# Staging-buffer rotation for the activation tiles loaded at the start of the fused projection phase

A Trainium2 kernel in raw Bass, reviewed for correctness before it was run.

## The reference

~~~python
import jax, jax.numpy as jnp
from jax import lax
import numpy as np
D_MODEL = 1024
BATCH = 1
SEQ = 1024
DEPTH = 1
N_META = 16
EPS = 1e-6
MLA_HEADS = 8
MLA_NOPE = 64
MLA_ROPE = 32
MLA_V = 64
Q_LORA = 384
KV_LORA = 256
ROPE_BASE = 10000.0
Q_BLOCK = 128
MLA_WIDTH = MLA_HEADS * MLA_V
HG_HEADS = 4
HG_DK = 128
HG_DV = 128
HG_CHUNK = 64
HG_FWIDTH = HG_HEADS * HG_DK
HG_WIDTH = HG_HEADS * HG_DV
N_GROUPS = 8
EXPERTS_PER_GROUP = 8
N_EXPERTS = N_GROUPS * EXPERTS_PER_GROUP
TOP_K = 2
D_EXPERT = 256
MOE_BLOCK = 128
IN_SIZES = (Q_LORA, KV_LORA, MLA_ROPE, HG_FWIDTH, HG_FWIDTH, HG_WIDTH, HG_WIDTH, D_MODEL, D_MODEL)
D_IN = sum(IN_SIZES)
kernel_name = 'hybrid_mla_hgrn2_hiermoe_block'
def rmsnorm(x, g):
    x32 = x.astype(jnp.float32)
    y = x32 * lax.rsqrt(jnp.mean(x32 * x32, axis=-1, keepdims=True) + EPS)
    return (y * g.astype(jnp.float32)).astype(x.dtype)
def rope_tables(L):
    inv = ROPE_BASE ** (-jnp.arange(0, MLA_ROPE, 2, dtype=jnp.float32) / MLA_ROPE)
    ang = jnp.arange(L, dtype=jnp.float32)[:, None] * inv[None, :]
    return jnp.cos(ang), jnp.sin(ang)
def apply_rope(x, cos, sin):
    x1, x2 = jnp.split(x.astype(jnp.float32), 2, axis=-1)
    return jnp.concatenate([x1 * cos - x2 * sin, x2 * cos + x1 * sin], axis=-1).astype(x.dtype)
def mla_branch(c_q, c_kv, k_pe, q_norm, w_uq, kv_norm, w_ukv, cos, sin):
    B, L, _ = c_q.shape
    q = (rmsnorm(c_q, q_norm) @ w_uq).reshape(B, L, MLA_HEADS, MLA_NOPE + MLA_ROPE)
    q_nope, q_pe = q[..., :MLA_NOPE], q[..., MLA_NOPE:]
    q_pe = apply_rope(q_pe, cos[:, None, :], sin[:, None, :])
    kv = (rmsnorm(c_kv, kv_norm) @ w_ukv).reshape(B, L, MLA_HEADS, MLA_NOPE + MLA_V)
    k_nope, v = kv[..., :MLA_NOPE], kv[..., MLA_NOPE:]
    k_pe = apply_rope(k_pe, cos, sin)
    k_idx = jnp.arange(L)
    scale = (MLA_NOPE + MLA_ROPE) ** -0.5
    def attend(qn, qp, q_idx):
        s = jnp.einsum('bqhd,bkhd->bhqk', qn, k_nope) + jnp.einsum('bqhd,bkd->bhqk', qp, k_pe)
        s = s.astype(jnp.float32) * scale
        s = jnp.where(k_idx[None, :] <= q_idx[:, None], s, -jnp.inf)
        p = jax.nn.softmax(s, axis=-1).astype(v.dtype)
        return jnp.einsum('bhqk,bkhd->bqhd', p, v)
    o_meta = attend(q_nope[:, :N_META], q_pe[:, :N_META], k_idx[:N_META])
    n_blk = (L - N_META) // Q_BLOCK
    def to_blocks(t):
        return jnp.moveaxis(t[:, N_META:].reshape(B, n_blk, Q_BLOCK, *t.shape[2:]), 1, 0)
    idx_blocks = jnp.arange(N_META, L).reshape(n_blk, Q_BLOCK)
    o_blocks = lax.map(lambda a: attend(*a), (to_blocks(q_nope), to_blocks(q_pe), idx_blocks))
    o_real = jnp.moveaxis(o_blocks, 0, 1).reshape(B, L - N_META, MLA_HEADS, MLA_V)
    return jnp.concatenate([o_meta, o_real], axis=1).reshape(B, L, MLA_WIDTH)
def hgrn2_branch(q_raw, f_raw, i_raw, g_raw, lb, hg_norm):
    B, L, _ = q_raw.shape
    f32 = jnp.float32
    f = lb.astype(f32) + (1.0 - lb.astype(f32)) * jax.nn.sigmoid(f_raw.astype(f32))
    log_f = jnp.log(f)
    k = 1.0 - f
    q = jax.nn.silu(q_raw.astype(f32))
    v = i_raw.astype(f32)
    pad = HG_CHUNK - N_META
    n_c = (L + pad) // HG_CHUNK
    def heads(t, d):
        t = t.reshape(B, L, HG_HEADS, d).transpose(0, 2, 1, 3)
        t = jnp.pad(t, ((0, 0), (0, 0), (pad, 0), (0, 0)))
        return jnp.moveaxis(t.reshape(B, HG_HEADS, n_c, HG_CHUNK, d), 2, 0)
    qc, kc, vc, lfc = heads(q, HG_DK), heads(k, HG_DK), heads(v, HG_DV), heads(log_f, HG_DK)
    causal = jnp.tril(jnp.ones((HG_CHUNK, HG_CHUNK), dtype=bool))
    def chunk_step(S, inp):
        q_c, k_c, v_c, lf_c = inp
        b = jnp.cumsum(lf_c, axis=2)
        o_inter = jnp.einsum('bhtk,bhkv->bhtv', q_c * jnp.exp(b), S)
        rel = b[:, :, :, None, :] - b[:, :, None, :, :]
        decay = jnp.exp(jnp.where(causal[:, :, None], rel, -jnp.inf))
        A = jnp.einsum('bhtk,bhsk,bhtsk->bhts', q_c, k_c, decay)
        o_c = o_inter + jnp.einsum('bhts,bhsv->bhtv', A, v_c)
        b_end = b[:, :, -1:, :]
        S_new = jnp.exp(b_end[:, :, 0, :, None]) * S + jnp.einsum(
            'bhsk,bhsv->bhkv', k_c * jnp.exp(b_end - b), v_c)
        return S_new, o_c
    S0 = jnp.zeros((B, HG_HEADS, HG_DK, HG_DV), f32)
    _, o = lax.scan(chunk_step, S0, (qc, kc, vc, lfc))
    o = jnp.moveaxis(o, 0, 2).reshape(B, HG_HEADS, n_c * HG_CHUNK, HG_DV)[:, :, pad:]
    o = o.transpose(0, 2, 1, 3)
    o = o * lax.rsqrt(jnp.mean(o * o, axis=-1, keepdims=True) + EPS)
    o = o.reshape(B, L, HG_WIDTH) * hg_norm.astype(f32) * jax.nn.silu(g_raw.astype(f32))
    return o.astype(q_raw.dtype)
def hier_moe(xf, w_group, b_group, w_route, b_route, w1, w3, w2):
    N, D = xf.shape
    g_logits = (xf @ w_group + b_group).astype(jnp.float32)
    p_group = jax.nn.softmax(g_logits, axis=-1)
    g_sel = jnp.argmax(g_logits, axis=-1)
    p_sel = jnp.take_along_axis(p_group, g_sel[:, None], axis=-1)
    e_logits = (xf @ w_route + b_route).astype(jnp.float32).reshape(N, N_GROUPS, EXPERTS_PER_GROUP)
    e_in_group = jnp.take_along_axis(e_logits, g_sel[:, None, None], axis=1)[:, 0]
    top_val, top_idx = lax.top_k(e_in_group, TOP_K)
    gate = (p_sel * jax.nn.softmax(top_val, axis=-1)).astype(xf.dtype)
    expert = g_sel[:, None] * EXPERTS_PER_GROUP + top_idx
    A = N * TOP_K
    flat_e = expert.reshape(A)
    flat_tok = jnp.broadcast_to(jnp.arange(N, dtype=jnp.int32)[:, None], (N, TOP_K)).reshape(A)
    flat_w = gate.reshape(A)
    order = jnp.argsort(flat_e)
    e_sorted = flat_e[order]
    counts = jnp.bincount(flat_e, length=N_EXPERTS)
    start = jnp.cumsum(counts) - counts
    padded = (counts + MOE_BLOCK - 1) // MOE_BLOCK * MOE_BLOCK
    p_end = jnp.cumsum(padded)
    p_start = p_end - padded
    dest = p_start[e_sorted] + (jnp.arange(A) - start[e_sorted])
    n_blocks = -(-A // MOE_BLOCK) + N_EXPERTS
    R = n_blocks * MOE_BLOCK
    buf_tok = jnp.full((R,), N, dtype=jnp.int32).at[dest].set(flat_tok[order])
    buf_w = jnp.zeros((R,), xf.dtype).at[dest].set(flat_w[order])
    blk_expert = jnp.minimum(
        jnp.searchsorted(p_end, jnp.arange(n_blocks) * MOE_BLOCK, side='right'), N_EXPERTS - 1)
    x_pad = jnp.concatenate([xf, jnp.zeros((1, D), xf.dtype)], axis=0)
    def expert_block(args):
        tok, e = args
        xb = x_pad[tok]
        hdn = jax.nn.silu(xb @ w1[e]) * (xb @ w3[e])
        return hdn @ w2[e]
    y = lax.map(expert_block, (buf_tok.reshape(n_blocks, MOE_BLOCK), blk_expert))
    y = y.reshape(R, D) * buf_w[:, None]
    return jnp.zeros((N + 1, D), xf.dtype).at[buf_tok].add(y)[:N]
def setup_inputs(seed: int = 0) -> dict:
    key = jax.random.key(seed)
    ks = jax.random.split(key, 24)
    f32 = jnp.float32
    def nrm(k, shape, scale):
        return jax.random.normal(k, shape, f32) * scale
    def gain(k, shape):
        return 1.0 + 0.02 * jax.random.normal(k, shape, f32)
    return {
        'x': nrm(ks[0], (BATCH, SEQ, D_MODEL), 1.0),
        'meta_tokens': nrm(ks[1], (N_META, D_MODEL), 1.0),
        'attn_norm': gain(ks[2], (DEPTH, D_MODEL)),
        'w_in': nrm(ks[3], (DEPTH, D_MODEL, D_IN), D_MODEL ** -0.5),
        'q_norm': gain(ks[4], (DEPTH, Q_LORA)),
        'w_uq': nrm(ks[5], (DEPTH, Q_LORA, MLA_HEADS * (MLA_NOPE + MLA_ROPE)), Q_LORA ** -0.5),
        'kv_norm': gain(ks[6], (DEPTH, KV_LORA)),
        'w_ukv': nrm(ks[7], (DEPTH, KV_LORA, MLA_HEADS * (MLA_NOPE + MLA_V)), KV_LORA ** -0.5),
        'lb_table': nrm(ks[8], (DEPTH + 1, HG_FWIDTH), 0.5),
        'hg_norm': gain(ks[9], (DEPTH, HG_WIDTH)),
        'w_br_mla': nrm(ks[10], (DEPTH, MLA_WIDTH, D_MODEL), MLA_WIDTH ** -0.5),
        'w_br_hgrn': nrm(ks[11], (DEPTH, HG_WIDTH, D_MODEL), HG_WIDTH ** -0.5),
        'b_gate': nrm(ks[12], (DEPTH, 2, D_MODEL), 0.02),
        'w_out': nrm(ks[13], (DEPTH, D_MODEL, D_MODEL), D_MODEL ** -0.5),
        'ffn_norm': gain(ks[14], (DEPTH, D_MODEL)),
        'w_group': nrm(ks[15], (DEPTH, D_MODEL, N_GROUPS), D_MODEL ** -0.5),
        'b_group': nrm(ks[16], (DEPTH, N_GROUPS), 0.01),
        'w_route': nrm(ks[17], (DEPTH, D_MODEL, N_EXPERTS), D_MODEL ** -0.5),
        'b_route': nrm(ks[18], (DEPTH, N_EXPERTS), 0.01),
        'w1': nrm(ks[19], (DEPTH, N_EXPERTS, D_MODEL, D_EXPERT), D_MODEL ** -0.5),
        'w3': nrm(ks[20], (DEPTH, N_EXPERTS, D_MODEL, D_EXPERT), D_MODEL ** -0.5),
        'w2': nrm(ks[21], (DEPTH, N_EXPERTS, D_EXPERT, D_MODEL), D_EXPERT ** -0.5),
        'final_norm': gain(ks[22], (D_MODEL,)),
    }
def reference(x, meta_tokens, attn_norm, w_in, q_norm, w_uq, kv_norm, w_ukv, lb_table, hg_norm,
              w_br_mla, w_br_hgrn, b_gate, w_out, ffn_norm, w_group, b_group, w_route, b_route,
              w1, w3, w2, final_norm):
    B, S, D = x.shape
    L = S + N_META
    h = jnp.concatenate([jnp.broadcast_to(meta_tokens[None].astype(x.dtype), (B, N_META, D)), x], axis=1)
    cos, sin = rope_tables(L)
    lbs = jnp.cumsum(jax.nn.softmax(lb_table.astype(jnp.float32), axis=0), axis=0)
    split_idx = [int(c) for c in np.cumsum(IN_SIZES)[:-1]]
    for l in range(DEPTH):
        u = rmsnorm(h, attn_norm[l])
        proj = u @ w_in[l]
        c_q, c_kv, k_pe, hq, hf, hi, hg, gm, gh = jnp.split(proj, split_idx, axis=-1)
        o_mla = mla_branch(c_q, c_kv, k_pe, q_norm[l], w_uq[l], kv_norm[l], w_ukv[l], cos, sin)
        o_hg = hgrn2_branch(hq, hf, hi, hg, lbs[l], hg_norm[l])
        gate_m = jax.nn.sigmoid(gm + b_gate[l, 0])
        gate_h = jax.nn.sigmoid(gh + b_gate[l, 1])
        merged = gate_m * (o_mla @ w_br_mla[l]) + gate_h * (o_hg @ w_br_hgrn[l])
        h = h + merged @ w_out[l]
        u = rmsnorm(h, ffn_norm[l])
        h = h + hier_moe(u.reshape(B * L, D), w_group[l], b_group[l], w_route[l], b_route[l],
                         w1[l], w3[l], w2[l]).reshape(B, L, D)
    return rmsnorm(h, final_norm)[:, N_META:]
_drawn_inputs = setup_inputs
def setup_inputs(seed=0):
    import zlib
    import numpy as np
    out = dict(_drawn_inputs(seed))
    spreads = {}
    factors = {'attn_norm': 3.287,
     'q_norm': 8.0,
     'kv_norm': 8.0,
     'hg_norm': 15.547,
     'b_gate': 6.649,
     'b_group': 36.88,
     'b_route': 39.944,
     'final_norm': 7.975,
     'ffn_norm': 8.0,
     'w_group': 2.729,
     'w_route': 2.915,
     'w1': 2.715}
    for name, (base, spread) in spreads.items():
        noise = np.random.default_rng([zlib.crc32(name.encode()), seed]).standard_normal(out[name].shape)
        drawn = base * np.exp(spread * noise) if base else spread * noise
        out[name] = __import__('jax').numpy.asarray(drawn.astype(out[name].dtype))
    for name, factor in factors.items():
        out[name] = (out[name] * factor).astype(out[name].dtype)
    return out
~~~

## The kernel before

This version failed with a data race:

~~~text
RaceCondition: Single-core race (core 0)
WRITE(h_kd) without proper synchronization with prior op WRITE(h_kd) that updates h_x_in3 to 32, but this WRITE only waited on h_x_in3 >= 16. Both are SDMA packets (numbered per (queue, engine) ring, over the whole run, in the order their producers registered them): prior is packets on HWDGE queue of SP (qSPDynamicHW) engines 0,1,2,3,4,5,6,7,8,9,10,11,12,13,14,15 (#11 on engine 0); current is packets on HWDGE queue of SP (qSPDynamicHW) engines 0,1,2,3,4,5,6,7,8,9,10,11,12,13,14,15 (#12 on engine 0): the two DMAs spray these bytes over their engines differently (or the simulator does not know w [cut]
Prior Instruction I-67 :  SP DMACopy wait:S[h_u_ok]>=4 out=[dt.float32@h_kd_set:[[1040, 16], [1, 1024]]] in=[dt.float32@in_meta_tokens_set:[[1024, 16], [1, 1024]]] queue=qSPDynamicHW mode=Copy oob_is_err=True cce_op=AluOpType.bypass single_packet=False ant_dge_precooked=True  update:S[h_x_in3]+=16
Current Instruction I-69 :  SP DMACopy wait:S[h_u_ok]>=5 out=[dt.float32@h_kd_set:[[1040, 128], [1, 1024]]] in=[dt.float32@in_x_set+917504:[[1024, 128], [1, 1024]]] queue=qSPDynamicHW mode=Copy oob_is_err=True cce_op=AluOpType.bypass single_packet=False ant_dge_precooked=True  update:S[h_x_in3]+=16
~~~

Parts that the change does not touch are left out, as marked.

~~~python
from contextlib import ExitStack
import numpy as np
import concourse.bass as bass
from concourse import mybir
F32 = mybir.dt.float32
F32R = mybir.dt.float32r
I32 = mybir.dt.int32
U32 = mybir.dt.uint32
ACT = mybir.ActivationFunctionType
ALU = mybir.AluOpType
AX = mybir.AxisListType
P = 128
D = 1024
DK = D // P
SEQ = 1024
TT = SEQ // P
META = 16
NT = SEQ + META
EPS = 1e-6
QL, KVL, ROPE = 384, 256, 32
NOPE, VD, HEADS = 64, 64, 8
QH = NOPE + ROPE
HG = 4
CH = 32
SCALE = QH ** -0.5
C_CQ, C_CKV = 0, QL
C_KPE = QL + KVL
C_HQ = C_KPE + ROPE
C_HF = C_HQ + 512
C_HI = C_HF + 512
C_HG = C_HI + 512
C_GM = C_HG + 512
GROUPS, PER_GROUP, EXPERTS, DE = 8, 8, 64, 256
ROWS = 4
SLOTS = 1024
CAP = 64
NBUF = 4
AHEAD = 3
SKIP = 4096.0
PIECES = [(0, 512), (512, 512), (SEQ, META)]
THIRDS = [(0, 352), (352, 352), (704, NT - 704)]
LATENT_BANKS = (0, 3)
SWAP = [(i + ROPE // 2) % ROPE for i in range(ROPE)]
class Steps:
    def __init__(self, eng, sem):
        self.eng, self.sem, self.base, self.k = eng, sem, 0, 0
    def mark(self, ins):
        ins.then_inc(self.sem, 1)
        self.k += 1
    def link(self, ins):
        self.mark(ins)
        self.eng.wait_ge(self.sem, self.base + self.k)
    def now(self):
        return self.base + self.k
    def enter(self, i, per):
        self.outer, self.per = self.base + self.k, per
        self.base, self.k = self.outer + i * per, 0
    def leave(self, n):
        assert self.k == self.per, (self.k, self.per)
        self.base, self.k = self.outer + n * self.per, 0
class Ctx:
    def __init__(self, a, out):
        self.x, self.meta_tokens, self.attn_norm, self.w_in = a["x"], a["meta_tokens"], a["attn_norm"], a["w_in"]
        self.q_norm, self.w_uq, self.kv_norm, self.w_ukv = a["q_norm"], a["w_uq"], a["kv_norm"], a["w_ukv"]
        self.lb_table, self.hg_norm, self.b_gate = a["lb_table"], a["hg_norm"], a["b_gate"]
        self.w_br_mla, self.w_br_hgrn, self.w_out = a["w_br_mla"], a["w_br_hgrn"], a["w_out"]
        self.ffn_norm, self.w_group, self.b_group = a["ffn_norm"], a["w_group"], a["b_group"]
        self.w_route, self.b_route, self.final_norm = a["w_route"], a["b_route"], a["final_norm"]
        self.w1, self.w3, self.w2 = a["w1"], a["w3"], a["w2"]
        self.rope_cos, self.rope_sin = a["rope_cos"], a["rope_sin"]
        self.out = out
def semaphores(nc, phase):
    made = []
    def clear():
        nc.clear_and_free_semaphores(made)
        nc.all_engine_barrier()
    phase.callback(clear)
    def sem(name):
        made.append(nc.alloc_semaphore(name=name))
        return made[-1]
    return sem
def wait(eng, sem, value):
    if not isinstance(value, int) or value > 0:
        eng.wait_ge(sem, value)
def settle(eng, g):
    eng.sem_inc(g.settled, 1)
def mm3(pe, out, lh, ll, rh, rl, start, stop):
    pe.matmul(out, lh, rh, start=start, stop=False)
    pe.matmul(out, lh, rl, start=False, stop=False)
    return pe.matmul(out, ll, rh, start=False, stop=stop)
def phase_project(nc, g):
    NCH = SEQ // CH
    NB = 2 * DK
    with ExitStack() as ph:
        sb = lambda n, s, d=F32: ph.enter_context(nc.sbuf_tensor(n, s, d))
        sem = semaphores(nc, ph)
        w = [sb(f"h_w{b}", [P, DK, P]) for b in range(2)]
        wh = [sb(f"h_wh{b}", [P, DK, P], F32R) for b in range(2)]
        wl = [sb(f"h_wl{b}", [P, DK, P], F32R) for b in range(2)]
        lb_raw, lb, oml, hgain = sb("h_lb_raw", [P, 2, HG]), sb("h_lb", [P, HG]), sb("h_oml", [P, HG]), sb("h_hgain", [P, HG])
        lbd = sb("h_lbd", [P, HG])
        bias = sb("h_bias", [P, NB])
        reset = sb("h_reset", [P, NT])
        causal = sb("h_causal", [P, P])
        f, k, lf, bb, d1 = sb("h_f", [P, NT]), sb("h_k", [P, NT]), sb("h_lf", [P, NT]), sb("h_b", [P, NT]), sb("h_d1", [P, SEQ])
        qs, ks, qd, kd = sb("h_qs", [P, SEQ]), sb("h_ks", [P, SEQ]), sb("h_qd", [P, SEQ]), sb("h_kd", [P, NT])
        q, vt = sb("h_q", [P, SEQ]), sb("h_vt", [P, NT])
        gt = [sb(f"h_gt{b}", [P, SEQ]) for b in range(2)]
        ot = sb("h_ot", [P, TT, P])
        dec = sb("h_dec", [P, NCH])
        v = sb("h_v", [P, TT + 1, P])
        kdn, kdm, at = sb("h_kdn", [P, P]), sb("h_kdm", [META, P]), sb("h_at", [P, P])
        S = sb("h_S", [P, 8, P])
        ss, junk = sb("h_ss", [P, TT]), sb("h_junk", [P, P])
        st = sb("h_st", [P, 2, TT + 1])
        on = vt[:, 0:SEQ]
        sg = [f[:, 0:SEQ], bb[:, 0:SEQ]]
        x = [qs[:, :], ks[:, :], qd[:, :], kd[:, 0:SEQ]]
        u = [q[:, :], vt[:, 0:SEQ]]
        square, gain = d1[:, :], gt[0][:, :]
        x_in = [sem(f"h_x_in{b}") for b in range(4)]
        gain_in, meta_in, cst_in, bias_in = sem("h_gain_in"), sem("h_meta_in"), sem("h_cst_in"), sem("h_bias_in")
        sum_ok, root_ok, u_ok, u_tr, uh_ok, ul_ok = (sem("h_sum_ok"), sem("h_root_ok"), sem("h_u_ok"), sem("h_u_tr"),
                                                     sem("h_uh_ok"), sem("h_ul_ok"))
        consts, cst, lb_ok, dv = sem("h_consts"), sem("h_cst"), sem("h_lb_ok"), sem("h_dv")
        w_in = [sem(f"h_w_in{b}") for b in range(2)]
        wh_ok, wl_ok, mm = sem("h_wh_ok"), sem("h_wl_ok"), sem("h_mm")
        sig_f, f_ok, lf_ok, b_ok, vt_ok, sig_q, q_ok, sig_g, g_ok = (
            sem("h_sig_f"), sem("h_f_ok"), sem("h_lf_ok"), sem("h_b_ok"), sem("h_vt_ok"), sem("h_sig_q"), sem("h_q_ok"),
            sem("h_sig_g"), sem("h_g_ok"))
        e_ok, m_ok, vtr, v_ok, ktr, kdn_ok, s0_mm, s0_ok = (
            sem("h_e_ok"), sem("h_m_ok"), sem("h_vtr"), sem("h_v_ok"), sem("h_ktr"), sem("h_kdn_ok"), sem("h_s0_mm"),
            sem("h_s0_ok"))
        a_mm, a_ok, kv_mm, s_ok, o_mm, o_ok, sq_ok, rt_ok, os_ok = (
            sem("h_a_mm"), sem("h_a_ok"), sem("h_kv_mm"), sem("h_s_ok"), sem("h_o_mm"), sem("h_o_ok"), sem("h_sq_ok"),
            sem("h_rt_ok"), sem("h_os_ok"))
        otr, on_ok, hi_ok, lo_ok, sg_ok = sem("h_otr"), sem("h_on_ok"), sem("h_hi_ok"), sem("h_lo_ok"), sem("h_sg_ok")
        sg_out = [sem(f"h_sg_out{b}") for b in range(2)]
        block = ph.enter_context(nc.Block())
        w_src = g.w_in[0].rearrange("(p j) n -> p j n", j=DK)
        bank = lambda i, a=0, n=512, rows=P: g.ps[0:rows, i * 512 + a:i * 512 + a + n]
        chunked = lambda t: t[:, 0:SEQ].rearrange("p (c t) -> p c t", t=CH)
        REAL, FULL = [(0, 512), (512, 512)], THIRDS
        RB, TB, AB, OB, ZB = 3, 4, 5, 6, 7
        KVB = lambda c: 4 + c
        JOBS = [(kind, r) for r in range(HG) for kind in "fiqg"] + [("s", n) for n in range(NB)] + [("c", 0), ("c", 1)]
        COL = {"f": C_HF, "i": C_HI, "q": C_HQ, "g": C_HG, "s": C_GM, "c": C_CQ}
        cols_of = lambda J: FULL if JOBS[J][0] in "fi" else REAL
        at_piece = [sum(len(cols_of(m)) for m in range(J)) for J in range(len(JOBS) + 1)]
        PER_BLOCK = 20
        ORDER = [0, 1, 2, 3, 4, 5, 6, TT, 7]
        place = lambda t: (META, SEQ) if t == TT else (P, t * P)
        xbuf = lambda n: 3 if n == 7 else n if n < 4 else n - 4 if n < 7 else n - 5
        STEPS = TT * 4 - 1
        @block.sync
        def _(sp):
            def load_x(n):
                rows, col = place(ORDER[n])
                if rows == META:
                    sp.dma_start(x[xbuf(n)][0:META, :], g.meta_tokens).then_inc(x_in[xbuf(n)], 16)
                else:
                    sp.dma_start(x[xbuf(n)], g.x[0, col:col + P, :]).then_inc(x_in[xbuf(n)], 16)
            def load_w(J):
                kind, r = JOBS[J]
                sp.dma_start(w[J % 2][:, :, :], w_src[:, :, COL[kind] + r * P:COL[kind] + (r + 1) * P]).then_inc(w_in[J % 2], 16)
            load_x(0)
            sp.dma_start(gain, g.attn_norm[0:1, :].to_broadcast([P, D])).then_inc(gain_in, 16)
            load_x(1)
            load_w(0)
            load_x(2)
            load_x(3)
            with nc.allow_non_contiguous_dma(reason="small vectors turned once"):
                sp.dma_start(lb_raw[:, :, :], g.lb_table.rearrange("a (h p) -> p a h", p=P)).then_inc(cst_in, 16)
                sp.dma_start(hgain[:, :], g.hg_norm[0].rearrange("(h p) -> p h", p=P)).then_inc(cst_in, 16)
            for n in range(4, TT + 1):
                sp.wait_ge(u_ok, n - 3)
                load_x(n)
            load_w(1)
            with nc.allow_non_contiguous_dma(reason="a small bias turned once"):
                sp.dma_start(bias[:, :], g.b_gate[0].rearrange("a (j p) -> p (a j)", p=P)).then_inc(bias_in, 16)
            for J in range(2, len(JOBS)):
                sp.wait_ge(wl_ok, J - 1)
                load_w(J)
        @block.gpsimd
        def _(pool):
            pool.memset(g.ident[:, :], 0.0).then_inc(consts, 1)
            pool.memset(g.ones[:, :], 1.0).then_inc(consts, 1)
            pool.memset(g.eps[:, :], EPS).then_inc(consts, 1)
            pool.wait_ge(consts, 3)
            pool.affine_select(out=g.ident[:, :], in_=g.ident[:, :], compare_op=ALU.not_equal, fill=1.0,
                               base=0, pattern=[[-1, P]], channel_multiplier=1).then_inc(consts, 1)
            pool.memset(reset[:, :], 1.0).then_inc(cst, 1)
            pool.memset(at[:, :], 0.0).then_inc(cst, 1)
            pool.wait_ge(cst, 2)
            pool.memset(reset[:, 0:SEQ:CH], 0.0).then_inc(cst, 1)
            pool.memset(reset[:, SEQ:SEQ + 1], 0.0).then_inc(cst, 1)
            cv = causal[:, :].rearrange("p (c t) -> p c t", t=CH)
            ov = g.ones[:, :].rearrange("p (c t) -> p c t", t=CH)
            pool.affine_select(out=cv, in_=ov, compare_op=ALU.is_ge, fill=0.0, base=0,
                               pattern=[[CH, P // CH], [1, CH]], channel_multiplier=-1).then_inc(cst, 1)
            pool.wait_ge(cst, 5)
            pool.affine_select(out=cv, in_=cv, compare_op=ALU.is_ge, fill=0.0, base=0,
                               pattern=[[-CH, P // CH], [0, CH]], channel_multiplier=1).then_inc(cst, 1)
            for n in range(NB):
                pool.wait_ge(sg_ok, 2 * n + 2)
                pool.dma_start(g.gates[n * P:(n + 1) * P, :], sg[n % 2]).then_inc(sg_out[n % 2], 16)
            for b in range(2):
                pool.wait_ge(sg_out[b], 16 * (NB // 2))
        @block.scalar
        def _(act):
            def sums(n):
                rows, _ = place(ORDER[n])
                act.wait_ge(x_in[xbuf(n)], 16 * (sum(xbuf(m) == xbuf(n) for m in range(n)) + 1))
                act.activation(square[0:rows, :], x[xbuf(n)][0:rows, :], ACT.Square,
                               accum_out=st[0:rows, 0, n:n + 1]).then_inc(sum_ok, 1)
                act.wait_ge(sum_ok, n + 1)
                act.activation(st[0:rows, 1, n:n + 1], st[0:rows, 0, n:n + 1], ACT.Sqrt, scale=1.0 / D,
                               bias=g.eps[0:rows, :]).then_inc(root_ok, 1)
            def high_u(n):
                rows, col = place(ORDER[n])
                for y in range(2):
                    act.wait_ge(u_tr, 2 * n + y + 1)
                    src = bank(4 + 2 * (n % 2) + y).rearrange("p (j t) -> p j t", j=4)
                    act.activation(g.uTh[:, 4 * y:4 * y + 4, col:col + rows], src[:, :, 0:rows], ACT.Copy).then_inc(uh_ok, 1)
            def split(J):
                if J >= 2:
                    act.wait_ge(mm, at_piece[J - 1])
                act.wait_ge(w_in[J % 2], 16 * (J // 2) + 16)
                act.activation(wh[J % 2][:, :, :], w[J % 2][:, :, :], ACT.Copy).then_inc(wh_ok, 1)
            def piece(J, n):
                kind, r = JOBS[J]
                c, m = cols_of(J)[n]
                p = at_piece[J] + n
                src = bank(p % 3, 0, m)
                act.wait_ge(mm, p + 1)
                if kind == "f":
                    if r:
                        act.wait_ge(b_ok, 3 * r)
                    act.activation(f[:, c:c + m], src, ACT.Sigmoid).then_inc(sig_f, 1)
                elif kind == "i":
                    if r:
                        act.wait_ge(lo_ok, 2 * r)
                    act.activation(vt[:, c:c + m], src, ACT.Copy).then_inc(vt_ok, 1)
                elif kind == "q":
                    act.activation(q[:, c:c + m], src, ACT.Sigmoid).then_inc(sig_q, 1)
                elif kind == "g":
                    act.activation(gt[r % 2][:, c:c + m], src, ACT.Sigmoid).then_inc(sig_g, 1)
                elif kind == "s":
                    if r >= 2:
                        act.wait_ge(sg_out[r % 2], 16 * (r // 2))
                    act.activation(sg[r % 2][:, c:c + m], src, ACT.Sigmoid, bias=bias[:, r:r + 1]).then_inc(sg_ok, 1)
            def kd_rows(r, t):
                act.wait_ge(ktr, 9 * r + t + 2)
                act.activation(kdn[:, :], bank(TB, 0, P), ACT.Copy).then_inc(kdn_ok, 1)
            def result(r, t):
                act.wait_ge(o_mm, 4 * (TT * r + t) + 4)
                act.activation(ot[:, t, :], bank(OB, 0, P), ACT.Copy).then_inc(o_ok, 1)
            def high_o(r, y):
                act.wait_ge(on_ok, 2 * r + y + 1)
                act.activation(g.ohTh[:, r, y * 512:(y + 1) * 512], on[:, y * 512:(y + 1) * 512], ACT.Copy).then_inc(hi_ok, 1)
            def decays(r):
                act.wait_ge(b_ok, 3 * r + 3)
                act.activation(kd[:, :], lf[:, :], ACT.Exp).then_inc(e_ok, 1)
                act.activation(ks[:, :], d1[:, :], ACT.Exp, scale=-1.0).then_inc(e_ok, 1)
                act.activation(qs[:, :], d1[:, :], ACT.Exp).then_inc(e_ok, 1)
                act.activation(qd[:, :], bb[:, 0:SEQ], ACT.Exp).then_inc(e_ok, 1)
                act.activation(dec[:, :], bb[:, CH - 1:SEQ:CH], ACT.Exp).then_inc(e_ok, 1)
            def values(r):
                for y in range(2):
                    act.wait_ge(vtr, 3 * r + y + 1)
                    act.activation(v[:, 4 * y:4 * y + 4, :], bank((RB, ZB)[y]).rearrange("p (t c) -> p t c", t=4),
                                   ACT.Copy).then_inc(v_ok, 1)
                act.wait_ge(vtr, 3 * r + 3)
                act.activation(v[0:META, TT, :], bank(AB, 0, P, META), ACT.Copy).then_inc(v_ok, 1)
            act.wait_ge(consts, 4)
            sums(0)
            sums(1)
            split(0)
            high_u(0)
            for n in range(1, TT + 1):
                if n + 1 <= TT:
                    sums(n + 1)
                high_u(n)
            act.wait_ge(dv, 1)
            act.activation(lb[:, :], lbd[:, :], ACT.Sigmoid).then_inc(lb_ok, 1)
            act.wait_ge(bias_in, 16)
            for B in range(HG + 1):
                r = B - 1
                for s in range(PER_BLOCK):
                    J = 4 * B + (0 if s < 6 else 1 if s < 12 else 2 if s < 16 else 3) if B < HG else 16 + s // 4
                    if s == 0 and r >= 0:
                        act.wait_ge(ktr, 9 * r + 1)
                        act.activation(kdm[:, :], bank(TB, 0, P, META), ACT.Copy).then_inc(kdn_ok, 1)
                        kd_rows(r, 0)
                        act.wait_ge(s0_mm, r + 1)
                        act.activation(S[:, 0, :], bank(ZB, 0, P), ACT.Copy).then_inc(s0_ok, 1)
                        piece(4 * r + 3, 1)
                    if s % 2 == 0 and s > 0:
                        t = s // 2 - 1
                        if r >= 0 and t + 1 < TT:
                            kd_rows(r, t + 1)
                        if B < HG:
                            piece(*((4 * B, t) if t < 3 else (4 * B + 1, t - 3) if t < 6 else
                                    (4 * B + 2, t - 6) if t < 8 else (4 * B + 3, t - 8)))
                        else:
                            piece(16 + t // 2, t % 2)
                        if r >= 0 and t < TT:
                            result(r, t)
                    if r >= 1 and s in (2, 4):
                        high_o(r - 1, s // 2 - 1)
                    if B < HG:
                        if s in (1, 7, 13):
                            split(J + 1)
                        if s == 8:
                            act.wait_ge(f_ok, B + 1)
                            act.activation(lf[:, :], f[:, :], ACT.Ln).then_inc(lf_ok, 1)
                    elif s % 4 == 1:
                        split(J + 1)
                    if s == 16:
                        if r >= 0:
                            act.wait_ge(sq_ok, TT * r + TT)
                            act.activation(ss[:, :], ss[:, :], ACT.Sqrt, scale=1.0 / P, bias=g.eps[:, :]).then_inc(rt_ok, 1)
                        if B < HG:
                            split(4 * B + 4)
                            decays(B)
                            values(B)
            piece(16 + 4, 1)
            for n in range(5, NB):
                split(16 + n + 1)
                piece(16 + n, 0)
                if n in (5, 6):
                    high_o(HG - 1, n - 5)
                piece(16 + n, 1)
            split(16 + NB + 1)
        @block.vector
        def _(dve):
            c = Steps(dve, dv)
            def scaled(n):
                rows, _ = place(ORDER[n])
                dve.wait_ge(root_ok, n + 1)
                c.link(dve.reciprocal(st[0:rows, 1, n:n + 1], st[0:rows, 1, n:n + 1]))
                dve.wait_ge(x_in[xbuf(n)], 16 * (sum(xbuf(m) == xbuf(n) for m in range(n)) + 1))
                if n >= 2:
                    dve.wait_ge(u_tr, 2 * (n - 2) + 2)
                dve.scalar_tensor_tensor(out=u[n % 2][0:rows, :], in0=x[xbuf(n)][0:rows, :], scalar=st[0:rows, 1, n:n + 1],
                                         in1=gain[0:rows, :], op0=ALU.mult, op1=ALU.mult).then_inc(u_ok, 1)
            def low_u(n):
                rows, col = place(ORDER[n])
                for y in range(2):
                    dve.wait_ge(uh_ok, 2 * n + y + 1)
                    src = bank(4 + 2 * (n % 2) + y).rearrange("p (j t) -> p j t", j=4)
                    dve.tensor_tensor(g.uTl[:, 4 * y:4 * y + 4, col:col + rows], src[:, :, 0:rows],
                                      g.uTh[:, 4 * y:4 * y + 4, col:col + rows].bitcast(F32), ALU.subtract).then_inc(ul_ok, 1)
# ... lines 354 to 439 left out
            for B in range(HG + 1):
                r = B - 1
                for s in range(PER_BLOCK):
# ... lines 443 to 453 left out
                    if r >= 1 and s in (1, 2, 3, 4):
                        if s % 2 == 1:
                            gated_o(r - 1, s // 2)
                        else:
                            low_o(r - 1, s // 2 - 1)
                    if B < HG:
# ... lines 460 to 488 left out
        def _(pe):
# ... lines 490 to 499 left out
            def cleared(p):
                J = max(m for m in range(len(JOBS)) if at_piece[m] <= p - 3)
# ... lines 502 to 509 left out
                elif kind == "g":
                    pe.wait_ge(g_ok, 2 * r + n)
                else:
                    pe.wait_ge(sg_ok, 2 * r + n)
            def half(J, n, y):
# ... lines 515 to 525 left out
            def turn(r, t):
                if t == 0:
                    pe.wait_ge(m_ok, 4 * r + 1)
                    pe.wait_ge(kdn_ok, 9 * r + 1)
                else:
                    pe.wait_ge(s_ok, STEPS * r + 4 * (t - 1) + 1)
                pe.transpose(bank(TB, 0, P), kd[:, t * P:(t + 1) * P], g.ident[:, :]).then_inc(ktr, 1)
            def scores(r, t):
                if t == 0:
                    pe.wait_ge(m_ok, 4 * r + 3)
                else:
                    pe.wait_ge(s_ok, STEPS * r + 4 * (t - 1) + 2)
                pe.matmul(bank(AB, 0, P), ks[:, t * P:(t + 1) * P], qs[:, t * P:(t + 1) * P],
                          start=True, stop=True).then_inc(a_mm, 1)
            def updates(r, t):
                pe.wait_ge(kdn_ok, 9 * r + t + 2)
                pe.wait_ge(a_ok, TT * r + t + 1)
                if t:
                    pe.wait_ge(o_ok, TT * r + t)
                    pe.wait_ge(s_ok, STEPS * r + 4 * t)
                else:
                    pe.wait_ge(s0_ok, r + 1)
                for ci in range(4):
# ... lines 549 to 608 left out
            NEXT = {0: (3,), 1: (4, 5), 2: (6,), 3: (7, 8)}
            NEEDS = (3, 6, 9)
            for B in range(HG + 1):
                for s in range(PER_BLOCK):
                    slot(B, s)
                    p = s // 2
                    if B < HG:
                        J, n = (4 * B, p) if p < 3 else (4 * B + 1, p - 3) if p < 6 else (4 * B + 2, p - 6) if p < 8 else (4 * B + 3, p - 8)
                    else:
                        J, n = 16 + p // 2, p % 2
                    if B == 0 and s < 6:
# ... lines 620 to 638 left out
def phase_latents(nc, g):
    with ExitStack() as ph:
        sb = lambda n, s, d=F32: ph.enter_context(nc.sbuf_tensor(n, s, d))
# ... lines 642 to 658 left out
        BLOCKS = [(C_CQ + i * P, P, real) for i in range(3)] + [(C_CKV + i * P, P, full) for i in range(2)] \
            + [(C_KPE - NOPE, QH, full)]
        NORMS = [(range(0, 3), SEQ, QL, g.cqh, g.cql, real), (range(3, 5), NT, KVL, g.ckh, g.ckl, full)]
# ... lines 662 to 710 left out
        def _(dve):
# ... lines 712 to 717 left out
            def squares(js, width, z):
                for j in js:
                    dve.wait_ge(raw_ok, mm_before[j + 1])
                    x = raw[:, j, 0:width]
                    if j == js[0]:
                        v.link(dve.tensor_tensor(sq[:, 0:width], x, x, ALU.mult))
                    else:
                        v.link(dve.tensor_tensor(rt[:, 0:width], x, x, ALU.mult))
                        ins = dve.tensor_tensor(sq[:, 0:width], sq[:, 0:width], rt[:, 0:width], ALU.add)
                        if j == js[-1]:
                            ins.then_inc(sq_ok, 1)
                        else:
                            v.link(ins)
                    if j == 2:
                        low(4)
            def normed(z):
                js, width, _, hi, lo, cols = NORMS[z]
                dve.wait_ge(rt_ok, 2 if z == 0 else 5)
                v.link(dve.reciprocal(rt[:, 0:width], rt[:, 0:width]))
                for j in js:
# ... lines 738 to 788 left out
def phase_heads(nc, g):
    with ExitStack() as ph:
        sb = lambda n, s, d=F32: ph.enter_context(nc.sbuf_tensor(n, s, d))
# ... lines 792 to 798 left out
        KVT = [sb(f"p_KVT{b}", [P, NT]) for b in range(2)]
# ... lines 800 to 809 left out
        Q_BANK, KV_BANK, V_BANK = 0, 2, 5
# ... lines 811 to 884 left out
        def _(dve):
# ... lines 886 to 892 left out
            def body(h, n, b):
                if has(h, 1):
                    low(h + 1, 1 - b)
                for x in range(2):
# ... lines 897 to 904 left out
                    if x == 0:
                        c.mark(ins)
                    else:
                        c.link(ins)
                dve.sem_inc(qp_ok, 1)
# ... lines 910 to 952 left out
def phase_attention(nc, g):
    with ExitStack() as ph:
        sb = lambda n, s, d=F32: ph.enter_context(nc.sbuf_tensor(n, s, d))
        sem = semaphores(nc, ph)
        pr = [sb(f"t_p{b}", [P, SEQ]) for b in range(2)]
        PT = [sb(f"t_PT{b}", [P, TT, P]) for b in range(2)]
# ... lines 959 to 969 left out
        PAIRS, REST = HEADS // 2, 2
        S_BANK, T_BANK, O_BANK, R_BANK = (0, 2), 4, 6, 4
        rows = lambda i: P - META if i == 0 else P
        qcol = lambda i: 0 if i == 0 else P * i - META
        groups = lambda i: [list(range(a, min(a + 4, i + 1))) for a in range(0, i + 1, 4)]
        steps = [(n, i) for n in range(PAIRS) for i in range(TT)]
# ... lines 976 to 979 left out
        turned = lambda k, n, m: g.ps[:, (T_BANK + k) * 512:(T_BANK + k) * 512 + n * P].rearrange(
            "p (t c) -> p t c", c=P)[:, :, 0:m]
        out_cols = lambda half: (0, 4 * P - META) if half == 0 else (4 * P - META, 4 * P)
        tbank = lambda i, b, gi: (b if i < 4 else gi)
        @block.sync
        def _(sp):
# ... lines 986 to 1051 left out
        def _(dve):
            c = Steps(dve, dv)
            def peak(k, b):
                n, i = steps[k]
                dve.wait_ge(s_mm[b], k + 1)
                d = score(b, i, P * i, P)
                c.link(dve.tensor_tensor(d, d, (mask if i else mask_0)[0:rows(i), :], ALU.add))
                dve.tensor_reduce(out=negmax[0:rows(i), b:b + 1], in_=score(b, i, 0, P * (i + 1)), axis=AX.X,
                                  op=ALU.max, negate=True).then_inc(mx_ok[b], 1)
# ... lines 1061 to 1110 left out
        def _(pe):
# ... lines 1112 to 1131 left out
            def weighted(k):
# ... lines 1133 to 1139 left out
                for gi, grp in enumerate(groups(i)):
                    pe.wait_ge(pa_ok, g_before[k] + gi + 1)
                    if gi == 0:
                        pe.wait_ge(pb_ok, k + 1)
                    else:
                        pe.wait_ge(pc_ok, spare_before[k] + 1)
                    for t in grp:
# ... lines 1147 to 1161 left out
            for x in range(3):
                if x == 2:
                    pe.wait_ge(pr_ok, 1)
                for t in range(4 * x, min(4 * x + 4, TT + 1)):
                    k = P if t < TT else META
                    ins = pe.transpose(g.ps[0:k, (T_BANK + x % 2) * 512 + t % 4 * P:(T_BANK + x % 2) * 512 + t % 4 * P + P],
                                       rest_p[:, t * P:t * P + k], g.ident[:, :])
                ins.then_inc(p_tr[REST], 1)
            pe.wait_ge(pr_ok, 3)
            for k, (n, i) in enumerate(steps):
# ... lines 1172 to 1178 left out
                if k == 0:
                    for y in range(PAIRS):
                        for t in range(TT + 1):
                            m = P if t < TT else META
                            for x in range(2):
                                h = 2 * y + x
# ... lines 1185 to 1200 left out
def phase_merge(nc, g):
    with ExitStack() as ph:
        sb = lambda n, s, d=F32: ph.enter_context(nc.sbuf_tensor(n, s, d))
# ... lines 1204 to 1275 left out
        def _(dve):
# ... lines 1277 to 1281 left out
            def merge(n, b, turn, first):
# ... lines 1283 to 1285 left out
                for r in range(2):
                    for q in range(2):
                        dve.wait_ge(mm_ok, 4 * n + 2 * r + q + 1)
                        cols = slice(q * 512, (q + 1) * 512)
                        c.mark(dve.tensor_tensor((m[b] if r == 0 else gate[b][:, 1, :])[:, cols], gate[b][:, r, cols],
                                                 bank(4 * b + 2 * r + q), ALU.mult))
                dve.wait_ge(dv, c.now())
# ... lines 1293 to 1327 left out
def phase_output(nc, g):
    with ExitStack() as ph:
        sb = lambda n, s, d=F32: ph.enter_context(nc.sbuf_tensor(n, s, d))
# ... lines 1331 to 1337 left out
        R = GROUPS + EXPERTS
        FILLS = EXPERTS * SLOTS * ROWS // P // SLOTS
# ... lines 1340 to 1344 left out
        M = [sb(f"f_M{b}", [P, 3, EXPERTS]) for b in range(2)]
# ... lines 1346 to 1601 left out
def phase_experts(nc, g):
    HALF = DE // 2
    with ExitStack() as ph:
        sb = lambda n, s, d=F32: ph.enter_context(nc.sbuf_tensor(n, s, d))
# ... lines 1606 to 1626 left out
        UP_BANK, X_BANK, Y_BANK, H_BANK = 0, 2, 4, 6
# ... lines 1628 to 1754 left out
def phase_overflow(nc, g):
    BLOCKS = (SLOTS // CAP - 1) * EXPERTS
    with ExitStack() as ph:
        sb = lambda n, s, d=F32: ph.enter_context(nc.sbuf_tensor(n, s, d))
# ... lines 1759 to 1770 left out
        X_BANK, UP_BANK, Y_BANK, H_BANK = 0, 2, 4, 6
# ... lines 1772 to 1872 left out
def phase_final(nc, g):
    with ExitStack() as ph:
        sb = lambda n, s, d=F32: ph.enter_context(nc.sbuf_tensor(n, s, d))
        sem = semaphores(nc, ph)
        NB = 4
# ... lines 1878 to 1942 left out
def program(nc, a, out):
    g = Ctx(a, out)
    g.gates = nc.dram_tensor("gates", [2 * D, SEQ], F32, kind="Internal").ap()
    g.merged = nc.dram_tensor("merged", [D, SEQ], F32, kind="Internal").ap()
    g.h = nc.dram_tensor("h_mid", [SEQ, D], F32, kind="Internal").ap()
    g.u2 = nc.dram_tensor("u_moe", [SEQ, D], F32, kind="Internal").ap()
    g.y = nc.dram_tensor("y_moe", [2 * SEQ, D], F32, kind="Internal").ap()
    g.table = nc.dram_tensor("slots", [EXPERTS * SLOTS, ROWS], F32, kind="Internal").ap()
    with ExitStack() as keep:
        g.most = keep.enter_context(nc.sbuf_tensor("most", [P, 1], I32))
        g.ident = keep.enter_context(nc.sbuf_tensor("ident", [P, P], F32))
        g.ones = keep.enter_context(nc.sbuf_tensor("ones", [P, P], F32))
        g.eps = keep.enter_context(nc.sbuf_tensor("eps", [P, 1], F32))
        g.settled = keep.enter_context(nc.semaphore("settled"))
        g.ps = keep.enter_context(nc.psum_tensor("ps", [P, 8 * 512], F32))
        left = lambda st, n, sh, d=F32: st.enter_context(nc.sbuf_tensor(n, sh, d))
        oh = ExitStack()
        g.ohTh, g.ohTl = left(oh, "ohTh", [P, HG, SEQ], F32R), left(oh, "ohTl", [P, HG, SEQ], F32R)
        with ExitStack() as ust:
            g.uTh = ust.enter_context(nc.sbuf_tensor("uTh", [P, DK, NT], F32R, side="right"))
            g.uTl = ust.enter_context(nc.sbuf_tensor("uTl", [P, DK, NT], F32R, side="right"))
# ... lines 1964 to 1970 left out
        with ExitStack() as qkv:
            right = lambda n, sh: qkv.enter_context(nc.sbuf_tensor(n, sh, F32, side="right"))
# ... lines 1973 to 1980 left out
        g.woh = wo.enter_context(nc.sbuf_tensor("woh", [P, DK, D], F32R, side="right"))
        g.wol = wo.enter_context(nc.sbuf_tensor("wol", [P, DK, D], F32R, side="right"))
# ... lines 1983 to 1988 left out
        g.w_up_in = [keep.enter_context(nc.semaphore(f"w_up_in{b}")) for b in range(NBUF)]
        g.w_down_in = [keep.enter_context(nc.semaphore(f"w_down_in{b}")) for b in range(NBUF)]
# ... lines 1991 to 1999 left out
_INPUTS = ["x", "meta_tokens", "attn_norm", "w_in", "q_norm", "w_uq", "kv_norm", "w_ukv", "lb_table", "hg_norm",
# ... lines 2001 to 2008 left out
def kernel(**inputs):
# ... lines 2010 to 2014 left out
    for name in _INPUTS + ["rope_cos", "rope_sin"]:
        a = cos if name == "rope_cos" else sin if name == "rope_sin" else np.ascontiguousarray(inputs[name])
        arrays["in_" + name] = a
        aps[name] = nc.dram_tensor("in_" + name, a.shape, mybir.dt.from_np(a.dtype), kind="ExternalInput").ap()
    out = nc.dram_tensor("out_0", (1, SEQ, D), F32, kind="ExternalOutput").ap()
# ... lines 2020 to 2023 left out
~~~

## The change

The projection phase loads nine token tiles (eight of 128 rows and one of 16 meta rows), normalises them and turns them into `uTh`/`uTl`. Four staging buffers borrowed from `h_qs`, `h_ks`, `h_qd` and `h_kd` hold the raw tiles. The change assigns tile `n` to buffer `n % 4`. Each load then reuses the buffer of the tile four places earlier, which is the distance the `u_ok` wait before each load is written for.

~~~diff
--- before.py
+++ after.py
@@ -149,9 +149,9 @@
         at_piece = [sum(len(cols_of(m)) for m in range(J)) for J in range(len(JOBS) + 1)]
         PER_BLOCK = 20
         ORDER = [0, 1, 2, 3, 4, 5, 6, TT, 7]
         place = lambda t: (META, SEQ) if t == TT else (P, t * P)
-        xbuf = lambda n: 3 if n == 7 else n if n < 4 else n - 4 if n < 7 else n - 5
+        xbuf = lambda n: n % 4
         STEPS = TT * 4 - 1
         @block.sync
         def _(sp):
             def load_x(n):
~~~

## The check

The check is the build for the chip, then a run in the instruction-level simulator with its race detector on. The run must end, and the outputs must be finite and agree with the reference within bounds. The ways it can end:

A. it passes
B. a data race: two accesses to the same memory (SBUF, PSUM or DRAM) that nothing orders, a PSUM bank conflict among them
C. a semaphore race: a wait that different increments can meet, or an increment or clear that is not ordered with a wait and can change what the wait sees
D. deadlock or hang: instructions wait on each other for ever, whether the build finds the cycle, the simulator stops, or the run times out
E. NaN or inf turns up in an output or on the way
F. wrong values: finite, but they differ from the reference by more than the check allows
G. a read of memory that was never written or still holds another tile's data, or an access out of bounds
H. the build refuses the kernel: no space, an operand or instruction that the hardware rules do not allow, or a check of the builder such as low-precision accumulation
I. the chip stops the program with an error

## The review, before the run

**The reported race.** The old map gave 0,1,2,3,0,1,2,3,3. Loads 7 and 8 both wrote `h_kd`, and load 8 waited only for `u_ok >= 5`. The new map gives 0,1,2,3,0,1,2,3,0.

`sp.wait_ge(u_ok, n - 3)` means that `scaled(n - 4)` has finished, and that is now the previous owner of the buffer for every n from 4 to 8. `scaled(n - 4)` waits for `root_ok`, which follows the ACT Square that also read the buffer. Both readers and the earlier DMA are therefore ordered before the new load. Closed.

**`x_in` counts.** The expression `16 * (sum(xbuf(m) == xbuf(n) ...) + 1)` is recomputed from the map. Buffer 0 gives 16, 32, 48 for n = 0, 4, 8. Buffer 3 gives 16, 32 for n = 3, 7. Two loads never share a semaphore in flight. Safe.

**Meta tile.** Load 7 writes only `x[3][0:16]`, and `sums` and `scaled` read only `0:rows`. No unwritten rows are read.

**Borrowed buffers.** `qs` now also receives tile 7 of the sequence. Its next writer is `decays(0)` on ACT. By then ACT has passed `high_u(8)`, which waits for `u_tr >= 18`; the turn of tile 8 must follow `u_ok` 9. `vt`, `q` and `gt[0]` are covered by the same chain. `d1` is rewritten by DVE only after the squares. Safe from the visible lines.

**Startup progress.** ACT runs `sums(n + 1)` before `high_u(n)`, and load 8 needs only `scaled(4)`. No cycle. PSUM banks 4 to 7 alternate by `n % 2`, while the first pieces use banks 0 to 2. `low_u` waits for `uh_ok`, so ACT and DVE do not read one bank together.

**What the earlier stop hid.** The old run ended during the first loads, so the head pipeline behind them was not reached in that run. The visible ACT waits there need counting.

- `f` pieces wait for `b_ok >= 3 * r`, produced one block earlier. Fine.
- `decays(B)` and `values(B)` at s = 16 come after `result(r, 7)`, so PE has finished with `qs`, `ks`, `qd`, `kd` and `v`. Fine.
- `gt` is double buffered. Its reuse follows `high_o(r - 2)`, which waits for `on_ok`. Fine.
- The `i` piece has `if r: act.wait_ge(lo_ok, 2 * r)`. Here `r` comes from `JOBS[J]`, so it is the head being projected and equals B.

Take B = 1, s = 8. Then t = 3 and the call is `piece(5, 0)`, job `("i", 1)`, so ACT waits for `lo_ok >= 2`.

The visible calls to `low_o` on DVE stand under `if r >= 1` with `r = B - 1`, so `low_o(0, ...)` first runs in block 2. The low part should also need `high_o(0, ...)`, which ACT issues at B = 2, s = 2 and 4. The gated output of head 0 needs `result(0, 7)`, which ACT issues at B = 1, s = 16. All of these ACT steps come after the wait in program order, and ScalarE's queue is strict FIFO (the Trainium skill, "PSUM — Partial Sum Buffer").

At that point `lo_ok` appears to be 0. Block B can supply at most `2 * (B - 1)`, while the wait asks for `2 * B`. The value fits a schedule that finishes one head before the next. It would also fit if `r` meant the loop's `B - 1`. In the piece as written it closes a cycle: ACT waits for DVE, which waits for ACT.

**Doubt.** `gated_o`, `low_o` and part of the DVE loop are not shown. Another increment of `lo_ok` there would break the cycle, but nothing visible calls for one.

**Least trust:** `act.wait_ge(lo_ok, 2 * r)` in the `i` branch of `piece`.

**Numerics and build.** The edit changes no shape, dtype or allocation. The earlier version built.

Chances: A 30%, B 8%, C 2%, D 53%, E 1%, F 3%, G 1%, H 1%, I 1%.

Forecast: D.

## The result

The version deadlocked.

~~~text
DeadlockException: Deadlock detected!
simulate(): machine quiescent with 11 timeline(s) still parked — deadlock:
  core 0 I-11713: parked on DeviceAcquire { device: Engine { engine: Activation, component: WAIT_STAGE }, role: OTHER, parts: DeviceParts { mask: 65535, mode: 0 } }
  core 0 I-154: parked on SemWait { wait: SyncWait { sync_type: semaphore, id: 154, ant_name: Some("h_sg_ok"), wait_mode: sem_ge_imm, wait_value: Some(2), wait_reg: None }, receive_overhead_ns: 8 }
  core 0 I-2165: parked on SemWait { wait: SyncWait { sync_type: semaphore, id: 146, ant_name: Some("h_o_ok"), wait_mode: sem_ge_imm, wait_value: Some(4), wait_reg: None }, receive_overhead_ns: 12 }
  core 0 I-349: parked on SemWait { wait: SyncWait { sync_type: semaphore, id: 153, ant_name: Some("h_lo_ok"), wait_mode: sem_ge_imm, wait_value: Some(2), wait_reg: None }, receive_overhead_ns: 8 }
  core 0 I-351: parked on DeviceAcquire { device: Engine { engine: Activation, component: WAIT_STAGE }, role: OTHER, parts: DeviceParts { mask: 65535, mode: 0 } }
  core 0 I-353: parked on DeviceAcquire { device: Engine { engine: Activation, component: WAIT_STAGE }, role: OTHER, parts: DeviceParts { mask: 65535, mode: 0 } }
  core 0 I-355: parked on DeviceAcquire { device: Engine { engine: Activation, component: WAIT_STAGE }, role: OTHER, parts: DeviceParts { mask: 65535, mode: 0 } }
  core 0 I-357: parked on DeviceAcquire { device: Engine { engine: Activation, component: WAIT_STAGE }, role: OTHER, parts: DeviceParts { mask: 65535, mode: 0 } }
  core 0 I-87: parked on SemWait { wait: SyncWait { sync_type: semaphore, id: 122, ant_name: Some("h_wl_ok"), wait_mode: sem_ge_imm, wait_value: Some(8), wait_reg: None }, receive_overhead_ns: 0 }
  core 0 I-987: parked on SemWait { wait: SyncWait { sync_type: semaphore, id: 146, ant_name: Some("h_o_ok"), wait_mode: sem_ge_imm, wait_value: Some(4), wait_reg: None }, receive_overhead_ns: 7 }
  core 0 I-989: parked on DeviceAcquire { device: Engine { engine: DVE, component: WAIT_STAGE }, role: OTHER, parts: DeviceParts { mask: 65535, mode: 0 } }
  Core 0: DVE waits for ACT, ACT waits for DVE.
  The program has branches, so an instruction said to be still to come may never run.
  Core 0: DVE is stuck at I-987 (TensorScalarPtr, kernel.py:411): h_o_ok (Sem146) is 3 and must be >= 4. ACT I-351 (Activation, kernel.py:257) would add 1, but comes 1 instruction after I-349, where ACT is stuck; 28 more instructions would add to it.
[cut]
~~~

## The repair

A later version passed the same check. Against the failing version:

~~~diff
--- before.py
+++ after.py
@@ -232,20 +232,20 @@
                 c, m = cols_of(J)[n]
                 p = at_piece[J] + n
                 src = bank(p % 3, 0, m)
                 act.wait_ge(mm, p + 1)
                 if kind == "f":
                     if r:
                         act.wait_ge(b_ok, 3 * r)
                     act.activation(f[:, c:c + m], src, ACT.Sigmoid).then_inc(sig_f, 1)
                 elif kind == "i":
-                    if r:
-                        act.wait_ge(lo_ok, 2 * r)
+                    if r >= 2:
+                        act.wait_ge(lo_ok, 2 * (r - 1))
                     act.activation(vt[:, c:c + m], src, ACT.Copy).then_inc(vt_ok, 1)
                 elif kind == "q":
                     act.activation(q[:, c:c + m], src, ACT.Sigmoid).then_inc(sig_q, 1)
                 elif kind == "g":
                     act.activation(gt[r % 2][:, c:c + m], src, ACT.Sigmoid).then_inc(sig_g, 1)
                 elif kind == "s":
                     if r >= 2:
                         act.wait_ge(sg_out[r % 2], 16 * (r // 2))
                     act.activation(sg[r % 2][:, c:c + m], src, ACT.Sigmoid, bias=bias[:, r:r + 1]).then_inc(sg_ok, 1)
~~~

## Why

**The fault.** The `"i"` branch of `piece` asks for more increments of `lo_ok` than can exist when it runs:

`if r:` / `act.wait_ge(lo_ok, 2 * r)`

Here `r` comes from `JOBS[J]`, so it is the head being projected and equals the loop's `B`. On DVE the calls stand under `if r >= 1 and s in (1, 2, 3, 4)` with `r = B - 1`, and call `low_o(r - 1, ...)`. Block B therefore supplies the low parts of head B - 2. By s = 8 of block B at most 2 * (B - 1) increments exist, while the wait asks for 2 * B. It is first wrong at B = 1: two are needed and none exist.

**Code order on ACT.** In block 1, results are issued at s = 2, 4 and 6 for t = 0, 1, 2, so `o_ok` reaches 3. At s = 8, t is 3. ACT issues `kd_rows(0, 4)`, then `piece(5, 0)`, then `result(0, 3)`. `piece(5, 0)` is job `("i", 1)` and holds the wait. `result(0, 3)` and the `high_o(0, ...)` calls of block 2 stand behind it.

**Code order on DVE.** The parked instruction needs `o_ok >= 4`. The only visible `low_o` calls for head 0 are in block 2, behind it.

So ACT waits at `lo_ok >= 2` for DVE's block 2, and DVE waits at `o_ok >= 4` for the result just behind ACT's wait.

**The message agrees.** I-349 is parked on `h_lo_ok` with value 2. `h_o_ok (Sem146) is 3 and must be >= 4`, and the next increment is the ACT instruction I-351 just behind I-349. Three done, one next and "28 more" make 32, which is `TT` times `HG`, the total that `result` adds. The wait for `h_wl_ok` 8 is `load_w(9)`: its eighth increment, in lines left out, should need `split(7)`, which ACT issues only at s = 13. The wait for `h_sg_ok` 2 is the first gate block, far later. These two are consequences.

**The change under review** did not create this wait; it edits only `xbuf`. The earlier run stopped on the race between I-67 and I-69, among the first loads, so the wait was never reached. With `n % 4` the run went through the loads into block 1, and the deadlock came first.

**The repair.** `if r >= 2:` with `lo_ok, 2 * (r - 1)` removes the cycle. The new value is what breaks it. It becomes what block B has supplied by s = 8: two at B = 2, four at B = 3, from the calls at s = 2 and 4. The guard drops the wait at r = 1, where the value would be zero. The guard alone with `2 * r` would ask for four at B = 2 when two can exist (not run).

This is a cure and not a loosened check. `on` is `vt[:, 0:SEQ]`, and gating head r - 2 in block r is the last such use before head r's `"i"` piece overwrites it. Heads 0 to r - 2 give 2 * (r - 1) increments, so the wait still covers that reader. For r = 1 no gated output has yet used the buffer. The remaining reader that the printed code points to, the transposes of head 0's values, is covered by `act.wait_ge(vtr, 3 * r + 3)` in `values(0)`, earlier on ACT. The later version passed the same check with the race detector on. Every other line in the repair's diff is context.

**Not settled.** The bodies of `gated_o` and `low_o` and the code at kernel.py:411 are left out, so what DVE I-987 computes is not shown. The message is cut before any list of who would increment `lo_ok`.

## On a chip

A chip would hang too: the cycle is made of the kernel's own semaphore waits, and `result(0, 3)` sits behind the blocked wait on ACT, whose queue is in order. The Trainium skill, "Debugging Trainium Hangs", names an unsatisfiable set of dependencies or semaphore waits as a cause of kernel-level hangs. No run on a chip is shown.

## The review in hindsight

The review was right. The deciding step was to ask which code the earlier stop had hidden and then count its waits. It compared the two meanings of `r`: "Block B can supply at most `2 * (B - 1)`, while the wait asks for `2 * B`." It named the trip, B = 1 at s = 8 in `piece(5, 0)`, and the run parked on exactly that value, `lo_ok >= 2`. Its remark that the value would fit if `r` meant the loop's `B - 1` is the arithmetic of the repair.

One detail was looser than it needed to be. The review held up the cycle with "The gated output of head 0 needs `result(0, 7)`", issued at s = 16. The cycle is tighter: `result(0, 3)` follows `piece(5, 0)` in the same s = 8 step, and DVE was already parked for that fourth increment. Reading the two calls in order inside the `if s % 2 == 0 and s > 0:` branch shows the ACT half. The DVE wait is in lines left out, so the review's doubt about hidden increments of `lo_ok` would have stood.

## What to carry to other kernels

When a change cures a failure that stopped the run early, count the semaphores of the code behind that point; the earlier run says nothing about it. In a software pipeline where producer and consumer lag by different numbers of blocks, write both the wait value and the available increments in terms of the outer loop index, and check the first trip on which the wait is active. A same-named index such as `r` can mean a different head in each helper. When lowering a wait, name every read and write it protects and confirm that the smaller count still covers each.
